# A change to a kernel

A Trainium2 kernel in raw Bass. Each change is traced through the code before it is run; then its result is given, and at the end why.

## The inputs

From the reference program:

~~~python
D_MODEL = 1024
BATCH = 1
SEQ = 1024
DEPTH = 2
DEC_BATCH = 8
DEC_SEQ = 16
PAST_LEN = 128
CHUNK = 64
Q_BLOCK = 128
N_MIXERS = 2
N_MLA = (DEPTH + 1) // 2
N_SB = DEPTH // 2
MLA_HEADS = 8
MLA_NOPE = 128
MLA_ROPE = 64
MLA_V = 128
MLA_Q_LORA = 512
MLA_KV_LORA = 256
MLA_IN = MLA_Q_LORA + MLA_KV_LORA + MLA_ROPE
ROPE_THETA = 10000.0
SB_HEADS = 16
SB_HEAD_DIM = 64
SB_WIDTH = SB_HEADS * SB_HEAD_DIM
D_FF = 4 * D_MODEL
EPS = 1e-6
kernel_name = 'hybrid_mla_stickbreaking_streaming_step'
_drawn_inputs = setup_inputs
def setup_inputs(seed: int = 0) -> dict:
    key = jax.random.key(seed)
    ks = jax.random.split(key, 24)
    f32 = jnp.float32
    def w(k, shape, fan_in):
        return jax.random.normal(k, shape, f32) * (fan_in ** -0.5)
    def gain(k, shape):
        return 1.0 + 0.1 * jax.random.normal(k, shape, f32)
    return {
        'x_prompt': jax.random.normal(ks[0], (BATCH, SEQ, D_MODEL), f32),
        'x_sample': jax.random.normal(ks[1], (DEC_BATCH, DEC_SEQ, D_MODEL), f32),
        'cache_mla_ckv': jax.random.normal(ks[2], (N_MLA, DEC_BATCH, PAST_LEN, MLA_KV_LORA), f32),
        'cache_mla_krope': jax.random.normal(ks[3], (N_MLA, DEC_BATCH, PAST_LEN, MLA_ROPE), f32),
        'cache_sb_k': jax.random.normal(ks[4], (N_SB, DEC_BATCH, PAST_LEN, SB_HEADS, SB_HEAD_DIM), f32),
        'cache_sb_v': jax.random.normal(ks[5], (N_SB, DEC_BATCH, PAST_LEN, SB_HEADS, SB_HEAD_DIM), f32),
        'norm_mix': gain(ks[6], (DEPTH, D_MODEL)),
        'norm_mlp': gain(ks[7], (DEPTH, D_MODEL)),
        'norm_final': gain(ks[8], (D_MODEL,)),
        'mla_w_in': w(ks[9], (N_MLA, D_MODEL, MLA_IN), D_MODEL),
        'mla_g_q': gain(ks[10], (N_MLA, MLA_Q_LORA)),
        'mla_w_qb': w(ks[11], (N_MLA, MLA_Q_LORA, MLA_HEADS * (MLA_NOPE + MLA_ROPE)), MLA_Q_LORA),
        'mla_g_kv': gain(ks[12], (N_MLA, MLA_KV_LORA)),
        'mla_w_kvb': w(ks[13], (N_MLA, MLA_KV_LORA, MLA_HEADS * (MLA_NOPE + MLA_V)), MLA_KV_LORA),
        'mla_w_o': w(ks[14], (N_MLA, MLA_HEADS * MLA_V, D_MODEL), MLA_HEADS * MLA_V),
        'sb_w_in': w(ks[15], (N_SB, D_MODEL, 3 * SB_WIDTH), D_MODEL),
        'sb_w_o': w(ks[16], (N_SB, SB_WIDTH, D_MODEL), SB_WIDTH),
        'mlp_w_up': w(ks[17], (DEPTH, D_MODEL, D_FF), D_MODEL),
        'mlp_w_down': w(ks[18], (DEPTH, D_FF, D_MODEL), D_FF),
    }
def setup_inputs(seed=0):
    import zlib
    import numpy as np
    out = dict(_drawn_inputs(seed))
    spreads = {}
    factors = {'mla_g_q': 3.319}
    for name, (base, spread) in spreads.items():
        noise = np.random.default_rng([zlib.crc32(name.encode()), seed]).standard_normal(out[name].shape)
        drawn = base * np.exp(spread * noise) if base else spread * noise
        out[name] = __import__('jax').numpy.asarray(drawn.astype(out[name].dtype))
    for name, factor in factors.items():
        out[name] = (out[name] * factor).astype(out[name].dtype)
    return out
~~~

## The kernel

This version passes the check below. Parts that the changes do not touch are left out, as marked.

~~~python
from contextlib import ExitStack
import numpy as np
import concourse.bass as bass
from concourse import mybir
F32 = mybir.dt.float32
F32R = mybir.dt.float32r
BF16 = mybir.dt.bfloat16
ACT = mybir.ActivationFunctionType
ALU = mybir.AluOpType
AX = mybir.AxisListType
P = 128
D_MODEL = 1024
KT = D_MODEL // P
SEQ = 1024
DEC_BATCH, DEC_SEQ, PAST = 8, 16, 128
NPT = SEQ // P
# ... lines 17 to 20 left out
QT, CT = Q_LORA // P, KV_LORA // P
MLA_IN = Q_LORA + KV_LORA + ROPE
SB_HEADS, SB_DIM = 16, 64
# ... lines 24 to 31 left out
GQ = 2 * P
def semaphores(nc, names):
    return {n: nc.alloc_semaphore(n) for n in names.split()}
def f32(ap):
    return ap.bitcast(F32)
def product(pe, out, w, m, start, stop):
    pe.matmul(out, w[0], m[0], start=start, stop=False)
    pe.matmul(out, w[0], m[1], start=False, stop=False)
    return pe.matmul(out, w[1], m[0], start=False, stop=stop)
# ... lines 41 to 44 left out
        self.sem, self.credit = nc.alloc_semaphore(name), credit
    def start(self, engine):
        engine.sem_inc(self.sem, self.credit)
    def wait(self, engine, count):
        engine.wait_ge(self.sem, count + self.credit)
def mla_input_stage(nc, io, scratch, raw):
    with nc.cleanup_on_exit(), ExitStack() as ctx:
        def sb(name, shape, dt=F32):
            return ctx.enter_context(nc.sbuf_tensor(name, shape, dt))
# ... lines 54 to 61 left out
        h_t = [[sb(f"a_h{u}{s}", [P, KT, P], F32R) for s in "hl"] for u in range(2)]
# ... lines 63 to 82 left out
        bank = ctx.enter_context(nc.psum_tensor("a_ps", [P, 8, 512], F32))
# ... lines 84 to 225 left out
        def _(pool):
# ... lines 227 to 235 left out
            def weights_rest(n):
                pool.wait_ge(s["a_w_hi"], n + 1)
                raw, hi, lo = pieces[n]
# ... lines 239 to 251 left out
        def _(dve):
# ... lines 253 to 293 left out
            def weights_rest(n):
                dve.wait_ge(s["a_w_hi"], n + 1)
                raw, hi, lo = pieces[n]
# ... lines 297 to 408 left out
def score_columns(q):
# ... lines 410 to 412 left out
    chunks, at = [], first
    while at < first + keys:
        end = min(512 * (at // 512 + 1), first + keys)
        chunks.append((at, end - at, at - first))
        at = end
# ... lines 418 to 424 left out
STEPS = 2 * NPT
# ... lines 426 to 436 left out
def mla_attention_stage(nc, io, scratch, raw):
# ... lines 438 to 443 left out
    with nc.cleanup_on_exit(), ExitStack() as ctx:
        def sb(name, shape, dt=F32):
            return ctx.enter_context(nc.sbuf_tensor(name, shape, dt))
        wq_raw, wkv_raw = raw
        wq = [sb(f"b_wq{s}", [P, QT, 2, NOPE], F32R) for s in "hl"]
        wkv = [sb(f"b_wkv{s}", [P, CT, 2, NOPE + VDIM], F32R) for s in "hl"]
        qn = [sb(f"b_qn{s}", [P, 2, TOK], F32R) for s in "hl"]
        kn = [sb(f"b_kn{s}", [P, 2, SEQ], F32R) for s in "hl"]
        v = [sb(f"b_v{s}", [P, NPT, 2 * VDIM], F32R) for s in "hl"]
        qr = sb("b_qr", [P, 2, SEQ], F32R)
        prob = [sb(f"b_p{u}", [P, SEQ]) for u in range(3)]
        pt = [[sb(f"b_pt{u}{s}", [P, NPT, GQ], F32R) for s in "hl"] for u in range(2)]
        o_st = [sb(f"b_o{u}", [P, GQ]) for u in range(2)]
        stat = sb("b_stat", [P, STEPS, 4])
        bank = ctx.enter_context(nc.psum_tensor("b_ps", [P, 8, 512], F32))
        score = [bank[:, 2 * u:2 * u + 2, :].rearrange("p b c -> p (b c)") for u in range(2)]
        cqT, ckvT, krT, ident = io["cqT"], io["ckvT"], io["krT"], io["ident"]
        def signal(name, credit=0):
            return Signal(nc, name, credit)
# ... lines 463 to 471 left out
        t_done, t_hi, t_lo = signal("b_t"), signal("b_t_hi"), signal("b_t_lo", 3)
# ... lines 473 to 475 left out
        def task_bank(m):
            return bank[:, 4 + m % 3, :]
# ... lines 478 to 520 left out
        def _(act):
            exp_done.start(act)
            o_done.start(act)
            def project_hi(i, n):
# ... lines 525 to 531 left out
                elif n < Q_TASKS + K_TASKS:
                    a, c = (n - Q_TASKS) // 2, (n - Q_TASKS) % 2
                    act.copy(kn[0][:, a, c * 512:(c + 1) * 512], ps).then_inc(proj_hi.sem, 1)
                else:
                    t = 2 * (n - Q_TASKS - K_TASKS)
                    act.copy(v[0][:, t:t + 2, :], ps.rearrange("p (t c) -> p t c", t=2)).then_inc(
                        proj_hi.sem, 1)
            def weights_hi(i):
                wq_in.wait(act, 32 * (i + 1))
                act.copy(wq[0][:], wq_raw[:]).then_inc(w_hi.sem, 1)
                wkv_in.wait(act, 16 * (i + 1))
                act.copy(wkv[0][:], wkv_raw[:]).then_inc(w_hi.sem, 1)
            def body(i, last):
                def exponential(n):
                    first, _, used = score_columns(n % NPT)
                    nbias.wait(act, STEPS * i + n + 1)
                    if n >= 3:
                        t_done.wait(act, T_TASKS * i + tasks_before(n - 2))
# ... lines 550 to 552 left out
                def transposed_hi(n):
                    g, at = n // 2, (n % 2) * P
                    for j, task in enumerate(transpose_tasks(n)):
                        m = tasks_before(n) + j
                        t_done.wait(act, T_TASKS * i + m + 1)
                        pv_done.wait(act, GROUPS * i + g - 1)
                        s0 = task[0][1]
                        act.copy(pt[g % 2][0][:, s0:s0 + len(task), at:at + P],
                                 task_bank(m)[:, 0:len(task) * P].rearrange(
                                     "p (s c) -> p s c", c=P)).then_inc(t_hi.sem, 1)
                def output(g):
                    pv_done.wait(act, GROUPS * i + g + 1)
                    o_out[g % 2].wait(act, 16 * (GROUPS // 2 * i + g // 2))
                    act.copy(o_st[g % 2][:], bank[:, 7, 0:GQ]).then_inc(o_done.sem, 1)
# ... lines 567 to 589 left out
        def _(dve):
# ... lines 591 to 596 left out
            def project_lo(i, n):
# ... lines 598 to 611 left out
                dve.tensor_tensor(out, src, f32(hi), ALU.subtract).then_inc(proj_lo.sem, 1)
            def weights_lo(i):
                w_hi.wait(dve, 2 * i + 1)
                dve.tensor_tensor(wq[1][:], wq_raw[:], f32(wq[0][:]), ALU.subtract).then_inc(w_lo.sem, 1)
                w_hi.wait(dve, 2 * i + 2)
                dve.tensor_tensor(wkv[1][:], wkv_raw[:], f32(wkv[0][:]), ALU.subtract).then_inc(w_lo.sem, 1)
            def body(i, last):
# ... lines 619 to 634 left out
                def transposed_lo(n):
                    g, at = n // 2, (n % 2) * P
                    for j, task in enumerate(transpose_tasks(n)):
                        m = tasks_before(n) + j
                        t_hi.wait(dve, T_TASKS * i + m + 1)
                        s0 = task[0][1]
                        hi, lo = (x[:, s0:s0 + len(task), at:at + P] for x in pt[g % 2])
                        dve.tensor_tensor(lo, task_bank(m)[:, 0:len(task) * P].rearrange(
                            "p (s c) -> p s c", c=P), f32(hi), ALU.subtract).then_inc(t_lo.sem, 1)
# ... lines 644 to 667 left out
        def _(pe):
# ... lines 669 to 694 left out
            def body(i, is_last):
# ... lines 696 to 711 left out
                def transposes(n):
                    normed.wait(pe, STEPS * i + n + 1)
                    for j, task in enumerate(transpose_tasks(n)):
                        m = tasks_before(n) + j
                        t_lo.wait(pe, T_TASKS * i + m - 2)
# ... lines 717 to 719 left out
                        last.then_inc(t_done.sem, 1)
                def values(g):
                    a, last_q = g // 4, 2 * (g % 4) + 1
                    t_lo.wait(pe, T_TASKS * i + tasks_before(2 * g + 2))
# ... lines 724 to 734 left out
                t_lo.wait(pe, T_TASKS * i)
# ... lines 736 to 757 left out
def mla_sample_stage(nc, io, scratch):
    assert (PAST + DEC_SEQ - 1) // CHUNK <= PAST // CHUNK
    with nc.cleanup_on_exit(), ExitStack() as ctx:
        def sb(name, shape, dt=F32):
            return ctx.enter_context(nc.sbuf_tensor(name, shape, dt))
        def signal(name, credit=0):
            return Signal(nc, name, credit)
# ... lines 765 to 778 left out
        bank = ctx.enter_context(nc.psum_tensor("c_ps", [P, 8, 512], F32))
# ... lines 780 to 786 left out
        recip, normed, t_done, t_out = (signal(f"c_{n}") for n in ("rc", "nd", "t", "to"))
# ... lines 788 to 808 left out
        def _(act):
# ... lines 810 to 824 left out
            def exponential(b):
                nbias.wait(act, b + 1)
                if b >= 2:
                    t_done.wait(act, b - 1)
# ... lines 829 to 838 left out
            for b in range(DEC_BATCH):
# ... lines 840 to 843 left out
                t_done.wait(act, b + 1)
                if b >= 2:
                    pv_done.wait(act, b - 1)
                act.copy(pT[b % 2][:, 0, :], bank[:, 4 + b % 2, 0:P]).then_inc(t_out.sem, 1)
                act.copy(pT[b % 2][0:DEC_SEQ, 1, :], bank[0:DEC_SEQ, 4 + b % 2, P:2 * P]).then_inc(
                    t_out.sem, 1)
# ... lines 850 to 888 left out
        def _(pe):
            for j in range(4):
                w_in[j].wait(pe, 16)
                for h in range(2):
                    for k in range(CT):
                        at = (h * CT + k) * P
# ... lines 895 to 921 left out
            def transposes(b):
                normed.wait(pe, b + 1)
                if b >= 2:
                    t_out.wait(pe, 2 * (b - 1))
                pe.transpose(bank[:, 4 + b % 2, 0:P], prob[b % 2][:, 0:PAST], ident[:])
                pe.transpose(bank[0:DEC_SEQ, 4 + b % 2, P:2 * P], prob[b % 2][:, PAST:KEYS],
                             ident[:]).then_inc(t_done.sem, 1)
            def values(b):
                t_out.wait(pe, 2 * (b + 1))
# ... lines 931 to 955 left out
            t_out.wait(pe, 2 * DEC_BATCH)
# ... lines 957 to 963 left out
class NormToFeatures:
    def __init__(self, nc, ctx, name, x, gain, xn, junk, h_t, bank, ident):
        self.x, self.gain, self.xn, self.junk, self.h_t, self.bank = x, gain, xn, junk, h_t, bank
        self.ident = ident
        self.stat = ctx.enter_context(nc.sbuf_tensor(f"{name}_stat", [P, NT, 3], F32))
        self.half = ctx.enter_context(nc.sbuf_tensor(f"{name}_half", [P, 1], F32))
        self.squared, self.mean, self.rs, self.normed, self.turned, self.hi, self.lo, self.half_set = (
            Signal(nc, f"{name}_{n}") for n in ("sq", "mean", "rs", "xn", "xt", "hi", "lo", "half"))
# ... lines 972 to 994 left out
    def pe_transposes(self, pe, t):
        self.normed.wait(pe, t + 1)
        for b in range(2):
            if t >= 2:
                self.lo.wait(pe, 2 * (t - 2) + b + 1)
# ... lines 1000 to 1006 left out
    def act_hi(self, act, t):
        for b in range(2):
            self.turned.wait(act, 2 * t + b + 1)
            act.copy(self.h_t[0][:, 4 * b:4 * b + 4, t * P:(t + 1) * P], self._bank(t, b)).then_inc(
                self.hi.sem, 1)
    def dve_lo(self, dve, t):
        for b in range(2):
            self.hi.wait(dve, 2 * t + b + 1)
            hi, lo = (h[:, 4 * b:4 * b + 4, t * P:(t + 1) * P] for h in self.h_t)
            dve.tensor_tensor(lo, self._bank(t, b), f32(hi), ALU.subtract).then_inc(self.lo.sem, 1)
def tokens_split(nc, ctx, name):
    hi = ctx.enter_context(nc.sbuf_tensor(f"{name}_h", [P, KT, TOK], F32R))
    with nc.sbuf_tensor(f"{name}_raw", [P, KT, TOK], F32) as raw:
        pass
    return raw, (hi, ctx.enter_context(nc.sbuf_tensor(f"{name}_l", [P, KT, TOK], F32R)))
def output_and_mlp_stage(nc, io, scratch, layer, w_o, load_x, tokens, next_gain):
# ... lines 1023 to 1025 left out
    GROUP = TOK // 3
# ... lines 1027 to 1031 left out
    with nc.cleanup_on_exit(), ExitStack() as ctx:
        name = f"m{layer}"
        def sb(n, shape, dt=F32, stack=ctx):
            return stack.enter_context(nc.sbuf_tensor(f"{name}_{n}", shape, dt))
        def signal(n, credit=0):
            return Signal(nc, f"{name}_{n}", credit)
        def split(n, shape, stack=ctx):
# ... lines 1039 to 1048 left out
        u_t = [sb(f"u{s}", [P, CH, TOK], F32R) for s in "hl"]
        with ExitStack() as late:
            gain_2 = sb("gain2", [P, D_MODEL], stack=late)
        w_up = [[sb(f"up0{s}", [P, KT, P], F32R) for s in "hl"]]
        with ExitStack() as early:
            xn = [sb(f"xn{u}", [P, D_MODEL], stack=early) for u in range(2)]
        w_up.append([sb(f"up1{s}", [P, KT, P], F32R) for s in "hl"])
# ... lines 1056 to 1061 left out
        bank = ctx.enter_context(nc.psum_tensor(f"{name}_ps", [P, 8, 512], F32))
# ... lines 1063 to 1080 left out
        def _(sp):
# ... lines 1082 to 1097 left out
            for g in range(2, len(O_PIECES)):
                load_outputs(g)
                if load_x and g == 2:
                    sp.dma_start(x[:, X_FIRST:NPT, :], rows[:, X_FIRST:, :]).then_inc(x_in[1].sem, 16)
            if load_x:
                sp.dma_start(x[:, NPT, :], io["x_sample"].rearrange("b s d -> (b s) d")).then_inc(x_in[2].sem, 16)
# ... lines 1104 to 1125 left out
        def _(act):
            relu_done.start(act)
            def output_hi(t):
# ... lines 1129 to 1131 left out
                act.copy(h_t[0][:, :, cols], o_raw[:, :, cols]).then_inc(o_hi.sem, 1)
            for k in range(KT):
                w_in[k].wait(act, 16)
                act.copy(w_o_t[k][1][0][:], w_o_t[k][0][:]).then_inc(w_hi.sem, 1)
# ... lines 1136 to 1146 left out
            def body(c, last):
                def up_split(j):
                    up_in.wait(act, 16 * (CH * c + j + 1))
                    up_done.wait(act, 3 * (CH * c + j) - 3)
                    act.copy(w_up[j % 2][0][:], up_raw[:]).then_inc(up_hi.sem, 1)
                up_split(0)
                up_split(1)
                for j in range(CH):
                    dn_in.wait(act, 16 * (CH * c + j + 1))
                    dn_done.wait(act, DOWN + DOWN * c)
                    act.copy(w_dn[j][0][:], dn_raw[:]).then_inc(dn_hi.sem, 1)
# ... lines 1158 to 1178 left out
        def _(pool):
# ... lines 1180 to 1183 left out
            for k in range(0, KT, 2):
                w_hi.wait(pool, k + 1)
                raw, (hi, lo) = w_o_t[k]
                pool.tensor_tensor(lo[:], raw[:], f32(hi[:]), ALU.subtract).then_inc(w_lo[0].sem, 1)
            for t in range(NT):
                norm.pool_inverse_rms(pool, t)
            def body(c, last):
                def up_rest(j):
                    up_hi.wait(pool, CH * c + j + 1)
                    pool.tensor_tensor(w_up[j % 2][1][:], up_raw[:], f32(w_up[j % 2][0][:]),
                                       ALU.subtract).then_inc(up_lo.sem, 1)
                up_rest(0)
                up_rest(1)
                for j in range(CH):
                    dn_hi.wait(pool, CH * c + j + 1)
                    pool.tensor_tensor(w_dn[j][1][:], dn_raw[:], f32(w_dn[j][0][:]), ALU.subtract).then_inc(
# ... lines 1200 to 1207 left out
        def _(dve):
# ... lines 1209 to 1211 left out
            def add(t, half, count):
                n = HALVES * t + half
                dn_done.wait(dve, count + n + 1)
# ... lines 1215 to 1217 left out
            def output_lo(t):
                o_hi.wait(dve, t + 1)
                hi, lo = (h[:, :, t * P:(t + 1) * P] for h in h_t)
                dve.tensor_tensor(lo, o_raw[:, :, t * P:(t + 1) * P], f32(hi), ALU.subtract).then_inc(o_lo.sem, 1)
            output_lo(0)
            for k in range(1, KT, 2):
                w_hi.wait(dve, k + 1)
                raw, (hi, lo) = w_o_t[k]
                dve.tensor_tensor(lo[:], raw[:], f32(hi[:]), ALU.subtract).then_inc(w_lo[1].sem, 1)
# ... lines 1227 to 1229 left out
            for t in range(NT + 2):
                if load_x and t in (0, X_FIRST, NPT):
                    x_in[(0, X_FIRST, NPT).index(t)].wait(dve, 16)
# ... lines 1233 to 1241 left out
            def body(c, last):
                for n in range(12):
# ... lines 1244 to 1251 left out
                    dve.tensor_tensor(u_t[1][:, j, cols], sq[n % 2][:], f32(u_t[0][:, j, cols]),
                                      ALU.subtract).then_inc(u_lo.sem, 1)
# ... lines 1254 to 1265 left out
        def _(pe):
            up_done.start(pe)
            dn_done.start(pe)
            def down(t, half, w, weights, count, ready=None):
                n = HALVES * t + half
                added.wait(pe, count + n - 2)
                for j, d in enumerate(weights):
                    if ready:
                        ready(j)
                    last = product(pe, bank[:, 4 + n % 3, :], [u[:, j, t * P:(t + 1) * P] for u in w],
# ... lines 1276 to 1287 left out
            def body(c, last):
                for n in range(12):
# ... lines 1290 to 1292 left out
                    if j == 0:
                        norm.lo.wait(pe, 2 * (NT if g == 2 else NT - 1))
                    for k in range(KT):
                        done = product(pe, bank[:, (n + 2) % 4, 0:GROUP], [w[:, k, :] for w in w_up[j % 2]],
                                       [h[:, k, g * GROUP:(g + 1) * GROUP] for h in h_t], k == 0, k == KT - 1)
                    done.then_inc(up_done.sem, 1)
# ... lines 1299 to 1311 left out
def sb_input_stage(nc, io, scratch, h_t, pair_raw):
    WIDTH = 512
    GROUPS_W = 3 * D_MODEL // WIDTH
    PIECES = 4
    with nc.cleanup_on_exit(), ExitStack() as ctx:
        def sb(name, shape, dt=F32):
            return ctx.enter_context(nc.sbuf_tensor(name, shape, dt))
        def signal(name, credit=0):
            return Signal(nc, name, credit)
        w = []
        for u in range(2 * PIECES):
            hi = sb(f"d_w{u}h", [P, 2, WIDTH], F32R)
            with nc.sbuf_tensor(f"d_w{u}raw", [P, 2, WIDTH], F32) as raw:
# ... lines 1325 to 1327 left out
        bank = ctx.enter_context(nc.psum_tensor("d_ps", [P, 8, 512], F32))
        w_in = [signal(f"d_w_in{u}") for u in range(2 * PIECES)]
        w_hi, w_lo = signal("d_w_hi"), [signal("d_wlo_dve"), signal("d_wlo_pool")]
        done, copied, stored = signal("d_done"), signal("d_copied"), [signal(f"d_st{u}") for u in range(3)]
        raw_in = signal("d_raw")
        TASKS = GROUPS_W * NT
# ... lines 1334 to 1336 left out
        def _(sp):
            def load(n):
                g, j = n // PIECES, n % PIECES
                if g >= 2:
                    done.wait(sp, NT * (g - 1))
                sp.dma_start(w[n % (2 * PIECES)][0][:], io["sb_w_in"][0].rearrange("(k p) n -> p k n", p=P)[
                    :, 2 * j:2 * j + 2, g * WIDTH:(g + 1) * WIDTH]).then_inc(w_in[n % (2 * PIECES)].sem, 16)
            def destination(g, t):
                kind, cols = g // 2, slice((g % 2) * WIDTH, (g % 2 + 1) * WIDTH)
                if kind == 0:
                    rows = scratch["q"]
                else:
                    rows = io[f"new_{'s' if t == NPT else 'p'}_sb_{'k' if kind == 1 else 'v'}"][0].rearrange(
                        "b s h c -> (b s) (h c)")
                    t = 0 if t == NPT else t
# ... lines 1352 to 1354 left out
            for n in range(TASKS):
# ... lines 1356 to 1360 left out
                if n == TASKS - 4:
                    for u in range(3):
                        stored[u].wait(sp, 16 * (TASKS - NT) // 3)
                    for kind in range(3):
                        load_raw_heads(sp, io, scratch, pair_raw, kind, 0, raw_in.sem)
            for u in range(3):
                stored[u].wait(sp, 16 * TASKS // 3)
            raw_in.wait(sp, 16 * sum(RAW_LOADS))
        @block.scalar
        def _(act):
            def weights_hi(n):
                w_in[n % (2 * PIECES)].wait(act, 16 * (n // (2 * PIECES) + 1))
                raw, hi, _ = w[n % (2 * PIECES)]
                act.copy(hi[:], raw[:]).then_inc(w_hi.sem, 1)
            for n in range(PIECES):
                weights_hi(n)
            for n in range(TASKS):
# ... lines 1378 to 1380 left out
                done.wait(act, n + 1)
                if n >= 3:
                    stored[n % 3].wait(act, 16 * (n // 3))
                act.copy(stage[n % 3][:], bank[:, 4 + n % 4, :]).then_inc(copied.sem, 1)
        def weights_rest(engine, n):
            w_hi.wait(engine, n + 1)
            raw, hi, lo = w[n % (2 * PIECES)]
            engine.tensor_tensor(lo[:], raw[:], f32(hi[:]), ALU.subtract).then_inc(w_lo[n % 2].sem, 1)
# ... lines 1389 to 1397 left out
        def _(pe):
            for n in range(TASKS):
# ... lines 1400 to 1402 left out
                for k in range(KT):
# ... lines 1404 to 1407 left out
                    last = product(pe, bank[:, 4 + n % 4, :], [h[:, k, t * P:(t + 1) * P] for h in h_t],
                                   [m[:, k % 2, :] for m in piece], k == 0, k == KT - 1)
                last.then_inc(done.sem, 1)
class SbSchedule:
    PAIRS = SB_HEADS // 2
    PAIR_STEPS = 2 * NPT
    STEPS = 2 * PAIR_STEPS
    PREPARE_TASKS = [(kind, a, 4 * half, 4) for kind in range(2) for a in range(2) for half in range(2)]
    PREPARE_TASKS[-1:] = [(1, 1, 4, 2), (1, 1, 6, 2)]
    PREPARE = len(PREPARE_TASKS)
    PREPARE_AT = (0, 1, 2, 4, 5, 6, 8, 9, 10)
    VALUES_AT = 4
# ... lines 1420 to 1424 left out
    def where(n):
        m = n % SbSchedule.PAIR_STEPS
        return n // SbSchedule.PAIR_STEPS % 2, m // 2 % 2, 2 * (m // 4) + m % 2
    @classmethod
    def tasks(cls, n, last):
        pair, _, q = cls.where(n)
        out = [("weights", t) for t in transpose_tasks(q)]
        m = n % cls.PAIR_STEPS
        if m in cls.PREPARE_AT and not (last and pair == 1):
            out.append(("prepare", cls.PREPARE_AT.index(m)))
        return out
# ... lines 1436 to 1441 stand in the diff
RAW_LOADS = 4, 4, 1
def load_raw_heads(sp, io, scratch, raw, kind, p, done):
    rows = (scratch["q"][0:SEQ, :], *(io[f"new_p_sb_{x}"][0, 0].rearrange("s h c -> s (h c)") for x in "kv"))[kind]
    if kind == 2:
        sp.dma_start(raw[2][:].rearrange("p t a o c -> p t (a o c)"), rows.rearrange("(t p) n -> p t n", p=P)[
            :, :, bass.ds(p * 2 * SB_DIM, 2 * SB_DIM)]).then_inc(done, 16)
        return
    src = rows.rearrange("(t p) (h c) -> p t h c", p=P, h=SB_HEADS)
    for a in range(2):
        for twice in range(2):
            sp.dma_start(raw[kind][:, :, a, twice, :], src[:, :, 2 * p + a, :]).then_inc(done, 16)
def sb_attention_stage(nc, io, scratch, raw):
# ... lines 1454 to 1459 stand in the diff
        def signal(name, credit=0):
# ... lines 1461 to 1484 stand in the diff
        def task_bank(m):
            return bank[:, 4 + m % 3, :]
        def operand(pair, index):
            kind, a, tile, tiles = S.PREPARE_TASKS[index]
            cols = slice(tile * P, (tile + tiles) * P)
            if kind == 0:
                q = q_st[pair][:, a, cols]
                return q, q[SB_DIM:P, :], slice(SB_DIM, P)
            hi, lo = (k[:, a, cols] for k in k_tt[pair])
            return hi, lo, slice(0, P)
# ... lines 1495 to 1500 left out
        def _(sp):
            def load_queries_keys(p):
                for kind in range(2):
                    load_raw_heads(sp, io, scratch, raw, kind, p, raw_in[kind].sem)
            def load_values(p):
                load_raw_heads(sp, io, scratch, raw, 2, p, v_in.sem)
            def store(i, g):
                o_done.wait(sp, S.GROUPS * i + g + 1)
                cols = slice((g % 4) * GQ, (g % 4 + 1) * GQ)
                sp.dma_start(scratch["oT"][2 * i + g // 4, :, cols], o_st[g % 2][:]).then_inc(
                    o_out[g % 2].sem, 16)
            def body(i, last):
                for pair in range(2):
# ... lines 1514 to 1520 stand in the diff
                                pair * S.PAIR_STEPS + S.PREPARE_AT[-1] + 1))
                            load_queries_keys(2 * i + pair + 2)
            for x in o_out:
                x.start(sp)
            for x, loads in zip(arrived, RAW_LOADS):
# ... lines 1526 to 1532 stand in the diff
                x.wait(sp, 16 * BODIES * S.GROUPS // 2)
        @block.scalar
        def _(act):
# ... lines 1536 to 1541 stand in the diff
                s_done.wait(act, S.STEPS * i + n + 1)
                scanned.wait(act, S.STEPS * i + n - 1)
                act.activation(keep[n % 2][:, 0:used], z, ACT.Sigmoid, scale=-SB_SCALE).then_inc(kept.sem, 1)
                if n >= 4:
                    t_done.wait(act, S.PREPARE + TASKS * i + S.before(n - 3, last))
# ... lines 1547 to 1558 stand in the diff
                    m = S.before(n, last) + j
                    t_done.wait(act, S.PREPARE + TASKS * i + m + 1)
                    if kind == "prepare":
                        prepare_hi(1 - S.where(n)[0], task, m)
# ... lines 1563 to 1571 stand in the diff
                act.copy(o_st[g % 2][:], bank[:, 7, 0:GQ]).then_inc(o_done.sem, 1)
            def step(i, n, last):
                if not (last and n + S.AHEAD >= S.STEPS):
# ... lines 1575 to 1581 stand in the diff
                    if not (last and m >= S.STEPS):
                        step(i, m, last)
                    if n % 4 == 3:
                        output(i, n // 4)
                    if not (last and m >= S.STEPS):
                        transposed_hi(i, m, last)
            for m in range(S.PREPARE):
# ... lines 1589 to 1597 stand in the diff
                step(0, n, False)
                transposed_hi(0, n, False)
            bodies(act, body)
        @block.gpsimd
        def _(pool):
            weighted.start(pool)
            def weigh(i, n):
                used = (S.where(n)[2] + 1) * P
# ... lines 1606 to 1611 left out
                for n in range(S.STEPS):
                    if not (last and n + S.AHEAD >= S.STEPS):
                        weigh(i, n + S.AHEAD)
            for n in range(S.AHEAD):
                weigh(0, n)
            bodies(pool, body)
# ... lines 1618 to 1632 stand in the diff
                weighted.wait(dve, S.STEPS * i + n - 1)
                dve.tensor_tensor_scan(rest[n % 2][:, SEQ - used:SEQ][:, ::-1], keep[n % 2][:, 0:used][:, ::-1],
                                       zero[:].broadcast_to([P, used]), 1.0, ALU.mult, ALU.add).then_inc(
                                           scanned.sem, 1)
            def prepare_lo(pair, index, m):
# ... lines 1638 to 1671 stand in the diff
        @block.tensor
        def _(pe):
            pv_done.start(pe)
            ident = io["ident"]
# ... lines 1676 to 1683 stand in the diff
                    for k in k_tt[pair]:
                        pe.matmul(score[n % 2][:, at:at + width], q_st[pair][:, a, q * P:(q + 1) * P],
                                  k[:, a, key:key + width], start=k is k_tt[pair][0],
                                  stop=k is k_tt[pair][1] and key + width < used)
                end = first + used
                pe.matmul(score[n % 2][:, end - P:end], io["ident16"][:], io["causal_mask"][:, 0:P],
                          start=False, stop=True).then_inc(s_done.sem, 1)
            def prepare(p, index, m):
                kind, a, tile, tiles = S.PREPARE_TASKS[index]
                raw_in[kind].wait(pe, 64 * (p + 1))
                for c in range(tiles):
                    last = pe.transpose(task_bank(m)[:, c * P:(c + 1) * P],
                                        raw[kind][:, tile + c, a, :, :].rearrange("p i c -> p (i c)"),
                                        ident[:])
                last.then_inc(t_done.sem, 1)
            def transposes(i, n, last):
# ... lines 1700 to 1706 stand in the diff
                    for c, (k, _) in enumerate(task):
                        t = pe.transpose(task_bank(m)[:, c * P:(c + 1) * P],
                                         take[n % 4][:, k * P:(k + 1) * P], ident[:])
                    t.then_inc(t_done.sem, 1)
# ... lines 1711 to 1727 stand in the diff
                    scores(i, n + S.AHEAD + 1)
                if not (last and n >= S.STEPS):
                    transposes(i, n, last)
            def body(i, last):
                for n in range(S.STEPS):
# ... lines 1733 to 1739 stand in the diff
                prepare(0, m, m)
            for n in range(S.AHEAD + 1):
                scores(0, n)
            for n in range(S.VALUES_LAG):
                step(0, n, False)
            bodies(pe, body)
def sb_sample_stage(nc, io, scratch):
    PAIRS = SB_HEADS // 2
    HALF = PAIRS // 2
    STEPS = 2 * DEC_BATCH
    ROWS = 2 * DEC_SEQ
    with nc.cleanup_on_exit(), ExitStack() as ctx:
        def sb(name, shape, dt=F32):
            return ctx.enter_context(nc.sbuf_tensor(name, shape, dt))
        def signal(name, credit=0):
            return Signal(nc, name, credit)
# ... lines 1756 to 1769 left out
        bank = ctx.enter_context(nc.psum_tensor("f_ps", [P, 8, 512], F32))
# ... lines 1771 to 1773 left out
        zeroed, const_done = signal("f_zeroed"), signal("f_const")
# ... lines 1775 to 1778 left out
        t_done, t_out, pv_done, o_out, stored = (signal(f"f_{n}") for n in ("t", "to", "pv", "oo", "st"))
# ... lines 1780 to 1801 left out
        def _(act):
            zeroed.wait(act, 2)
            for j in range(2):
                qt_done.wait(act, j + 1)
                for c in range(HALF):
                    for a in range(2):
                        rows, at = slice(a * SB_DIM, (a + 1) * SB_DIM), (2 * c + a) * DEC_SEQ
                        act.copy(q_z[rows, :, j * HALF + c, at:at + DEC_SEQ],
                                 bank[rows, j, c * P:(c + 1) * P].rearrange("p (b q) -> p b q", b=DEC_BATCH)
                                 ).then_inc(q_out.sem, 1)
            def past_keys(b):
                for j in range(2):
# ... lines 1814 to 1816 left out
                    act.copy(keysT[b % 2][:, j * HALF:(j + 1) * HALF, 0:PAST], bank[:, j, :].rearrange(
                        "p (a c) -> p a c", a=HALF)).then_inc(kt_past.sem, 1)
            def sigmoids(n):
                z = bank[:, 2 + n % 2, 0:KEYS]
                s_done.wait(act, n + 1)
                if n >= 2:
                    scanned.wait(act, n - 1)
                    t_done.wait(act, n - 1)
# ... lines 1825 to 1828 left out
            for n in range(STEPS):
# ... lines 1830 to 1834 left out
                t_done.wait(act, n + 1)
                if n >= 2:
                    pv_done.wait(act, n - 1)
                act.copy(wT[n % 2][:, 0, :], bank[:, 4 + n % 2, 0:P]).then_inc(t_out.sem, 1)
                act.copy(wT[n % 2][0:DEC_SEQ, 1, :], bank[0:DEC_SEQ, 4 + n % 2, P:2 * P]).then_inc(t_out.sem, 1)
        @block.vector
        def _(dve):
            dve.memset(q_z[:, DEC_BATCH // 2:], 0.0).then_inc(zeroed.sem, 1)
            for x in rest:
                dve.memset(x[:, KEYS:KEYS + 1], 1.0).then_inc(const_done.sem, 1)
            dve.memset(zero[:], 0.0).then_inc(const_done.sem, 1)
            const_done.wait(dve, 3)
# ... lines 1847 to 1856 left out
            def output(n):
                b, half = n // 2, n % 2
                pv_done.wait(dve, n + 1)
                for a in range(2):
                    rows = slice(a * SB_DIM, (a + 1) * SB_DIM)
# ... lines 1862 to 1884 left out
        def _(pe):
# ... lines 1886 to 1904 left out
            def scores(n):
# ... lines 1906 to 1911 left out
                for c in range(HALF):
                    pair = half * HALF + c
                    pe.matmul(z, q_z[:, b, pair, :], keysT[b % 2][:, pair, :], start=c == 0, stop=False)
                pe.matmul(z[:, PAST:KEYS], io["ident16"][:], io["causal_mask"][:, P:P + DEC_SEQ],
                          start=False, stop=True).then_inc(s_done.sem, 1)
            def transposes(n):
                weighted.wait(pe, n + 1)
                if n >= 2:
                    t_out.wait(pe, 2 * (n - 1))
                pe.transpose(bank[:, 4 + n % 2, 0:P], take[n % 2][:, 0:PAST], ident[:])
                pe.transpose(bank[0:DEC_SEQ, 4 + n % 2, P:2 * P], take[n % 2][:, PAST:KEYS],
                             ident[:]).then_inc(t_done.sem, 1)
            def values(n):
                b, half = n // 2, n % 2
                t_out.wait(pe, 2 * (n + 1))
                if n >= 2:
                    o_out.wait(pe, 2 * (n - 1))
                for c in range(HALF):
                    pair, cols = half * HALF + c, slice(c * ROWS, (c + 1) * ROWS)
                    out = bank[:, 6 + n % 2, cols]
                    pe.matmul(out, cache_v[:, b, pair, :], wT[n % 2][:, 0, cols], start=True, stop=False)
                    last = pe.matmul(out, new_v[:, b, pair, :], wT[n % 2][0:DEC_SEQ, 1, cols],
# ... lines 1934 to 1949 left out
def build(nc, io):
    with ExitStack() as ctx:
        def sb(name, shape, dt=F32):
            return ctx.enter_context(nc.sbuf_tensor(name, shape, dt))
# ... lines 1954 to 1957 left out
        scratch = {
            "qr": nc.dram_tensor("scratch_qr", (HEADS, P, TOK), F32, kind="Internal").ap(),
            "oT": nc.dram_tensor("scratch_oT", (KT, P, TOK), F32, kind="Internal").ap(),
# ... lines 1961 to 2021 left out
    for name, shape in _OUTS:
# ... lines 2023 to 2026 left out
~~~

## The check

Each version is built for the chip and then run in the instruction-level simulator with its race detector on. The run must end, and the outputs must be finite and agree with the reference within bounds. A version can fail by a data race, a semaphore race, a deadlock, NaN or inf, wrong values, a read of memory that it has not written, or a refusal by the build. The simulator fills memory that was never written with NaN and refuses most reads of bytes that still belong to an earlier tile. The race detector takes semaphore waits and drains, with what follows from them, as order. Queue order serves between TensorE's matmuls and transposes, except in the row-tile case below; on another engine it does not order a compute instruction's write after an earlier compute instruction's read, whatever the distance. It also counts as data races, when nothing orders them, two engines on one PSUM bank and 32-partition quadrant, reads included; two matmuls from different row tiles of one tiling mode into one bank and quadrant; and two Pool instructions in which different Q7 cores both read or both write the same 16 partitions, the cores being counted from each operand's start partition. A wait on an engine's compute instruction covers its earlier compute instructions. Most reads of SBUF or PSUM bytes last written under another tensor's name are refused, padding included.

## Change 1, to the kernel above

~~~diff
--- before.py
+++ after.py
@@ -1436,6 +1436,10 @@
     @classmethod
     def before(cls, n, last=False):
         return sum(len(cls.tasks(m, last)) for m in range(n))
+    @classmethod
+    def prepared(cls, index, last=False):
+        kinds = [kind for m in range(cls.STEPS) for kind, _ in cls.tasks(m, last)]
+        return kinds[:max(index, 0)].count("prepare")
 def raw_heads(nc, ctx, name):
     return [ctx.enter_context(nc.sbuf_tensor(f"{name}_raw_{x}", [P, NPT, 2, n, SB_DIM], F32))
             for x, n in (("q", 2), ("k", 2), ("v", 1))]
@@ -1454,6 +1458,7 @@
     S = SbSchedule
     BODIES = S.PAIRS // 2
     TASKS = S.before(S.STEPS)
+    PREPARED = S.prepared(TASKS)
     with nc.cleanup_on_exit(), ExitStack() as ctx:
         def sb(name, shape, dt=F32):
             return ctx.enter_context(nc.sbuf_tensor(name, shape, dt))
@@ -1461,24 +1466,24 @@
             return Signal(nc, name, credit)
         q_st = [sb(f"e_q{u}", [P, 2, SEQ], F32R) for u in range(2)]
         k_tt = [[sb(f"e_k{u}{s}", [P, 2, SEQ], F32R) for s in "hl"] for u in range(2)]
-        v = [[sb(f"e_v{u}{s}", [P, NPT, 3 * SB_DIM], F32R) for s in "hl"] for u in range(2)]
+        v = [sb(f"e_v{u}", [P, NPT, 3 * SB_DIM]) for u in range(2)]
         raw_heads(nc, ctx, "e")
         v_raw = raw[2][:, :, :, 0, :]
         keep = [sb(f"e_u{u}", [P, SEQ]) for u in range(2)]
         take = [sb(f"e_b{u}", [P, SEQ]) for u in range(4)]
         rest = [sb(f"e_r{u}", [P, SEQ + 1]) for u in range(2)]
-        pt = [[sb(f"e_pt{u}{s}", [P, NPT, GQ], F32R) for s in "hl"] for u in range(2)]
+        pt = [sb(f"e_pt{u}", [P, NPT, GQ]) for u in range(2)]
         o_st = [sb(f"e_o{u}", [P, GQ]) for u in range(2)]
         zero = sb("e_zero", [P, 1])
         bank = ctx.enter_context(nc.psum_tensor("e_ps", [P, 8, 512], F32))
         score = [bank[:, 2 * u:2 * u + 2, :].rearrange("p b c -> p (b c)") for u in range(2)]
         raw_in = [signal(f"e_{x}_in") for x in "qk"]
-        v_in, v_hi, v_lo = (signal(f"e_v_{x}") for x in ("in", "hi", "lo"))
+        v_in, v_out = (signal(f"e_v_{x}") for x in ("in", "out"))
         arrived = [*raw_in, v_in]
         s_done = signal("e_s")
         kept, taken = signal("e_kept", 2), signal("e_taken", 2)
         scanned, weighted = signal("e_scan", 2), signal("e_weighted", 2)
-        t_done, t_hi, t_lo = signal("e_t"), signal("e_t_hi"), signal("e_t_lo", 3)
+        t_done, t_out, t_lo = signal("e_t"), signal("e_t_out", 3), signal("e_t_lo")
         pv_done, o_done = signal("e_pv", 2), signal("e_o", 1)
         const_done = signal("e_const")
         o_out = [signal(f"e_o_out{u}", 16) for u in range(2)]
@@ -1514,7 +1519,7 @@
                     for g in range(4):
                         store(i, 4 * pair + g)
                         if g == 1 and not last:
-                            v_lo.wait(sp, 2 * i + pair + 2)
+                            v_out.wait(sp, 2 * i + pair + 2)
                             load_values(2 * i + pair + 2)
                         if g == 2 and not last:
                             t_done.wait(sp, S.PREPARE + TASKS * i + S.before(
@@ -1526,7 +1531,7 @@
                 sp.sem_inc(x.sem, 16 * loads)
             t_done.wait(sp, S.PREPARE)
             load_queries_keys(1)
-            v_lo.wait(sp, 1)
+            v_out.wait(sp, 1)
             load_values(1)
             bodies(sp, body)
             for x in o_out:
@@ -1536,6 +1541,7 @@
             kept.start(act)
             taken.start(act)
             o_done.start(act)
+            t_out.start(act)
             def weights(i, n, last=False):
                 first, _, used = score_columns(S.where(n)[2])
                 z = score[n % 2][:, first:first + used]
@@ -1547,12 +1553,12 @@
                 act.activation(take[n % 4][:, 0:used], z, ACT.Sigmoid, scale=SB_SCALE).then_inc(taken.sem, 1)
             def prepare_hi(pair, index, m):
                 hi = operand(pair, index)[0]
-                act.copy(hi, task_bank(m)[:, 0:hi.shape[1]]).then_inc(t_hi.sem, 1)
-            def values_hi(p, pair):
+                act.copy(hi, task_bank(m)[:, 0:hi.shape[1]]).then_inc(t_out.sem, 1)
+            def values_in(p, pair):
                 v_in.wait(act, 16 * (p + 1))
                 pv_done.wait(act, S.UNITS // 2 * (p - 1))
-                act.copy(v[pair][0][:].rearrange("p t (b c) -> p t b c", b=3)[:, :, ::2, :],
-                         v_raw).then_inc(v_hi.sem, 1)
+                act.copy(v[pair][:].rearrange("p t (b c) -> p t b c", b=3)[:, :, ::2, :],
+                         v_raw).then_inc(v_out.sem, 1)
             def transposed_hi(i, n, last):
                 unit, at = n // 2, (n % 2) * P
                 for j, (kind, task) in enumerate(S.tasks(n, last)):
@@ -1563,9 +1569,9 @@
                         continue
                     pv_done.wait(act, S.UNITS * i + unit - 1)
                     s0 = task[0][1]
-                    act.copy(pt[unit % 2][0][:, s0:s0 + len(task), at:at + P],
+                    act.copy(pt[unit % 2][:, s0:s0 + len(task), at:at + P],
                              task_bank(m)[:, 0:len(task) * P].rearrange("p (s c) -> p s c", c=P)).then_inc(
-                                 t_hi.sem, 1)
+                                 t_out.sem, 1)
             def output(i, g):
                 pv_done.wait(act, S.UNITS * i + 2 * g + 2)
                 o_out[g % 2].wait(act, 16 * (S.GROUPS // 2 * i + g // 2))
@@ -1575,7 +1581,7 @@
                     weights(i, n + S.AHEAD, last)
                 pair, m = S.where(n)[0], n % S.PAIR_STEPS
                 if m == S.VALUES_AT and not (last and pair == 1):
-                    values_hi(2 * i + pair + 1, 1 - pair)
+                    values_in(2 * i + pair + 1, 1 - pair)
             def body(i, last):
                 for n in range(S.STEPS):
                     m = n + S.OUTPUT_LAG
@@ -1589,9 +1595,9 @@
                 t_done.wait(act, m + 1)
                 prepare_hi(0, m, m)
             v_in.wait(act, 16)
-            const_done.wait(act, 4)
-            act.copy(v[0][0][:].rearrange("p t (b c) -> p t b c", b=3)[:, :, ::2, :],
-                     v_raw).then_inc(v_hi.sem, 1)
+            const_done.wait(act, 2)
+            act.copy(v[0][:].rearrange("p t (b c) -> p t b c", b=3)[:, :, ::2, :],
+                     v_raw).then_inc(v_out.sem, 1)
             for n in range(S.AHEAD):
                 weights(0, n)
             for n in range(S.OUTPUT_LAG):
@@ -1618,15 +1624,14 @@
         @block.vector
         def _(dve):
             scanned.start(dve)
-            t_lo.start(dve)
-            for x in (*v[0], *v[1]):
-                dve.memset(f32(x[:, :, SB_DIM:2 * SB_DIM]), 0.0).then_inc(const_done.sem, 1)
-            for x in (*pt[0], *pt[1]):
-                dve.memset(f32(x[:, 0, 0:P]), 0.0).then_inc(const_done.sem, 1)
+            for x in v:
+                dve.memset(x[:, :, SB_DIM:2 * SB_DIM], 0.0).then_inc(const_done.sem, 1)
+            for x in pt:
+                dve.memset(x[:, 0, 0:P], 0.0).then_inc(const_done.sem, 1)
             for x in rest:
                 dve.memset(x[:, SEQ:SEQ + 1], 1.0).then_inc(const_done.sem, 1)
             dve.memset(zero[:], 0.0).then_inc(const_done.sem, 1)
-            const_done.wait(dve, 11)
+            const_done.wait(dve, 7)
             def scan(i, n):
                 used = (S.where(n)[2] + 1) * P
                 kept.wait(dve, S.STEPS * i + n + 1)
@@ -1638,34 +1643,20 @@
                 hi, lo, rows = operand(pair, index)
                 dve.tensor_tensor(lo, task_bank(m)[rows, 0:hi.shape[1]], f32(hi[rows, :]), ALU.subtract).then_inc(
                     t_lo.sem, 1)
-            def values_lo(p, pair):
-                v_hi.wait(dve, p + 1)
-                hi, lo = (x[:].rearrange("p t (b c) -> p t b c", b=3)[:, :, ::2, :] for x in v[pair])
-                dve.tensor_tensor(lo, v_raw, f32(hi), ALU.subtract).then_inc(v_lo.sem, 1)
-            def transposed_lo(i, n, last):
-                unit, at = n // 2, (n % 2) * P
+            def prepare_tasks(i, n, last):
                 for j, (kind, task) in enumerate(S.tasks(n, last)):
                     m = S.before(n, last) + j
-                    t_hi.wait(dve, S.PREPARE + TASKS * i + m + 1)
                     if kind == "prepare":
+                        t_out.wait(dve, S.PREPARE + TASKS * i + m + 1)
                         prepare_lo(1 - S.where(n)[0], task, m)
-                        continue
-                    s0 = task[0][1]
-                    hi, lo = (x[:, s0:s0 + len(task), at:at + P] for x in pt[unit % 2])
-                    dve.tensor_tensor(lo, task_bank(m)[:, 0:len(task) * P].rearrange(
-                        "p (s c) -> p s c", c=P), f32(hi), ALU.subtract).then_inc(t_lo.sem, 1)
             def body(i, last):
                 for n in range(S.STEPS):
                     if not (last and n + S.AHEAD >= S.STEPS):
                         scan(i, n + S.AHEAD)
-                    pair, m = S.where(n)[0], n % S.PAIR_STEPS
-                    if m == S.VALUES_AT and not (last and pair == 1):
-                        values_lo(2 * i + pair + 1, 1 - pair)
-                    transposed_lo(i, n, last)
+                    prepare_tasks(i, n, last)
             for m in range(S.PREPARE):
-                t_hi.wait(dve, m + 1)
+                t_out.wait(dve, m + 1)
                 prepare_lo(0, m, m)
-            values_lo(0, 0)
             for n in range(S.AHEAD):
                 scan(0, n)
             bodies(dve, body)
@@ -1676,8 +1667,7 @@
             def scores(i, n):
                 pair, a, q = S.where(n)
                 if n % S.PAIR_STEPS == 0:
-                    last_task = S.before((n - S.PAIR_STEPS) + S.PREPARE_AT[-1] + 1) if n else 0
-                    t_lo.wait(pe, S.PREPARE + TASKS * i + last_task)
+                    t_lo.wait(pe, S.PREPARE + PREPARED * i + (S.PREPARE if n == S.PAIR_STEPS else PREPARED if n else 0))
                 taken.wait(pe, S.STEPS * i + n - 1)
                 first, chunks, used = score_columns(q)
                 for at, width, key in chunks:
@@ -1700,7 +1690,8 @@
                 weighted.wait(pe, S.STEPS * i + n + 1)
                 for j, (kind, task) in enumerate(S.tasks(n, last)):
                     m = S.before(n, last) + j
-                    t_lo.wait(pe, S.PREPARE + TASKS * i + m - 2)
+                    t_out.wait(pe, S.PREPARE + TASKS * i + m - 2)
+                    t_lo.wait(pe, S.PREPARE + PREPARED * i + S.prepared(m - 2, last))
                     if kind == "prepare":
                         prepare(2 * i + n // S.PAIR_STEPS + 1, task, m)
                         continue
@@ -1711,17 +1702,16 @@
             def values(i, unit, last):
                 g, a, pair = unit // 2, unit % 2, unit // (S.UNITS // 2)
                 last_q = 2 * (g % 4) + 1
-                t_lo.wait(pe, S.PREPARE + TASKS * i + S.before(2 * unit + 2, last))
+                t_out.wait(pe, S.PREPARE + TASKS * i + S.before(2 * unit + 2, last))
                 if unit % (S.UNITS // 2) == 0:
-                    v_lo.wait(pe, 2 * i + pair + 1)
+                    v_out.wait(pe, 2 * i + pair + 1)
                 if a == 0:
                     o_done.wait(pe, S.GROUPS * i + g)
                 order = [(last_q, 0)] + [(k, k + 1) for k in range(last_q)]
                 for k, slot in order:
-                    done = product(pe, bank[:, 7, 0:GQ],
-                                   [x[:, k, a * SB_DIM:a * SB_DIM + P] for x in v[pair]],
-                                   [x[:, slot, :] for x in pt[unit % 2]], a == 0 and k == last_q,
-                                   a == 1 and k == last_q - 1)
+                    done = pe.matmul(bank[:, 7, 0:GQ], v[pair][:, k, a * SB_DIM:a * SB_DIM + P],
+                                     pt[unit % 2][:, slot, :], start=a == 0 and k == last_q,
+                                     stop=a == 1 and k == last_q - 1)
                 done.then_inc(pv_done.sem, 1)
             def step(i, n, last):
                 if not (last and n + S.AHEAD + 1 >= S.STEPS):
@@ -1733,7 +1723,7 @@
                     step(i, n + S.VALUES_LAG, last)
                     if n % 2 == 1:
                         values(i, n // 2, last)
-            const_done.wait(pe, 11)
+            const_done.wait(pe, 7)
             for m in range(S.PREPARE):
                 if m >= 3:
                     t_lo.wait(pe, m - 2)
~~~

### Trace

1. Hunks in order.
 - `SbSchedule` gains `prepared(index, last)`, a count of prepare tasks in a prefix.
 - A constant `PREPARED` appears.
 - `v` and `pt` shrink from hi/lo F32R pairs to single F32 tensors `e_v{u}` and `e_pt{u}`.
 - `v_hi`/`v_lo` become `v_out`. `t_hi` becomes `t_out` (credit 3), and `t_lo` loses its credit.
 - SP waits on `v_out`.
 - ACT starts `t_out`, and `values_in` writes `v`. `transposed_hi` writes `pt`, and `const_done` becomes 2.
 - DVE has four fewer memsets and waits for 7. `values_lo` and the weight half of `transposed_lo` go.
 - PE has new `t_lo` counts in `scores` and `transposes`, `t_out` and `v_out` waits in `values`, and one matmul in place of `product`.

2. Constants. DVE increments `const_done` for two `v`, two `pt`, two `rest` and one `zero`, which makes 7. Both `const_done.wait(dve, 7)` and `const_done.wait(pe, 7)` match. ACT's wait for 2 covers both `v` memsets, issued first on DVE. The `v` copy writes columns 0:64 and 128:192 (`::2` of three blocks), and the memset writes 64:128, so all 192 columns are written under the new names before PE reads them. For `pt`, `[:, 0, 0:P]` is the memset part. An even q has no slot 0 in the pairing `(last_q, 0)`, so that zero block serves it, as `values` needs.

3. Operands. `pe.matmul(bank[:, 7, 0:GQ], v[...], pt[...])` has F32 on both sides, 128 stationary columns and 256 moving columns. The output is 1 KiB in one bank. The Trainium skill's PSUM page limits one output to one bank and gives `start` the role of clearing bits. Start is true only for a=0, k=last_q, and a=1 accumulates on the same columns. With last_q=1 the order is k=1, then k=0; with last_q=7 it is 7, 0..6. Stop is at a=1, k=last_q-1, which is the last in both. Precision is not lowered by dropping the split on this operand pair. SBUF use falls, so no sum is needed.

4. Values buffer. `values_in` for p waits for `v_in` and for `pv_done` at 8(p-1), if a pair has 8 units; that protects the buffer of p-2. `v_out` counts 1 in the preamble, then p+1. PE's first unit of a pair waits `2*i + pair + 1`, which equals p+1. SP waits 1 before loading p=1 and `2*i+pair+2` before loading p=2i+pair+2. ACT is now the only reader of `v_raw`, so its increment frees the raw buffer fully.

5. Task counts. `PREPARE_TASKS` has 8 entries, with the last replaced by two, so `PREPARE` is 9 and `PREPARED` is 18. If a weight task holds at most four blocks, q=0..7 give 1,1,1,1,2,2,2,2 tasks, twice per pair, so 24 + 9 = 33 per pair and `TASKS` = 66. Both 9 and 66 are multiples of 3, so banks 4..6 rotate across bodies. ACT increments `t_out` once per task of either kind, so its numbering is the old `t_hi` one. DVE increments `t_lo` only for prepares: 9 in the preamble, then 9 per pair.

6. Does DVE read a bank together with ACT? `prepare_tasks` waits `t_out` at PREPARE + TASKS*i + m + 1, the ACT copy of that same task. ACT's next copies are in other banks until PE rewrites this one. The preamble waits m+1, and PE there waits `t_lo` at m-2 with credit 0. For m=3 that is 1, the DVE read of task 0; for m=8 it is 6. DVE follows ACT, so both readers are covered.

7. `scores` waits. n=0, i=0: 9. n=16: 9 + 18i + 9, all prepares of pair 1's operands. n=32 (next body's first, issued from body i): 9 + 18i + 18. Each is the exact number of low parts issued up to step 10 of the relevant pair. For n=16 in the last body, pair 0 still prepares nine, so the wait is reachable.

8. Bank reuse in `transposes`. Task m overwrites the bank of m-3, so the first m-2 tasks must be evacuated. `t_out` at m-2 covers ACT. `t_lo` needs the prepares in that prefix. Body start: m=0 gives `max(index, 0)` = 0, so all previous prepares are awaited. Those end at step 10 of a pair, so no cycle arises. Middle: step 2 of pair 0 has its weight task at m=4; m-2=2 covers tasks 0 and 1, and task 1 is a prepare, giving 1. Exact. Last body, pair 1: `last` drops its prepares in both counts.

9. Overflow: `body` on PE calls `step(i, n + S.VALUES_LAG, last)`, so n reaches 32 when not last, and goes beyond it if the lag is above 1. There m = 66+j and so on, but `prepared` builds `kinds` over `range(cls.STEPS)` only. Can a prepare be missed? Step 32 holds tasks 66 (weights) and 67 (prepare); step 33 holds 68 and 69. For m=69 the prefix is 67 tasks, 0..66, whose prepares number 18, and the truncated list gives 18. Exact so far. Step 34 holds m=70, which reuses the bank of 67, a prepare: prefix 68 should give 19, and the list gives 18. DVE's read of 67 would then be unordered against the transpose.

10. Is step 34 issued from the earlier body? Only if `VALUES_LAG` is 3 or more. That constant is in omitted lines. Bounds from the code: with a lag of 4, at odd n the transposes of n+4 could wait for ACT's copy in step n+3, unit n//2+2. That copy needs `values(n//2)`, placed after, so the passing code would hang. Lags 1 to 3 remain. For a lag of 3, no other chain helps: `weighted` for step 34 rests on `scan(34)`, which DVE issues before `prepare_tasks(32)` when AHEAD is at least 2. With 1 or 2 the truncated list is exact.

11. `values` ordering. `t_out` at before(2*unit+2) covers both steps' ACT copies. ACT's rewrite of `pt[unit % 2]` waits `pv_done` at unit-1, which is the last use by unit-2. No DVE access to `pt` remains after the memset, so the removed `t_lo` wait protected nothing still present.

12. Removed DVE work. `keep`, `take` and `rest` are guarded by `scanned`, `weighted`, `taken` and `t_done`, not by the removed subtracts. Rewrites of `q_st` and `k_tt` follow PE's prepare transposes, queued after the old pair's scores. `t_out.start(act)` precedes ACT's other work, so the credit arrives without a dependency.

13. Weighing. All printed counts agree. The riskiest access is the transpose into a bank whose prepare DVE still reads, closed by `t_lo.wait(pe, S.PREPARE + PREPARED * i + S.prepared(m - 2, last))`. That line is exact inside a body and for two steps past its end. A lag of three would make it a data race. No printed line establishes that lag, and nothing else fails, so a pass is the forecast, with a race as the alternative.

Verdict before the run: it passes the check (chance of passing: 67 in 100).

### Result

The version failed with a data race.

~~~text
RaceCondition: Single-core race (core 0)
WRITE(e_u0) without proper synchronization with prior op WRITE(d_raw_k) that updates e_k_in to 80, but this WRITE only waited on e_k_in >= 64 since its last clear or decrement (153 increments before that are not counted). The prior op is SDMA packets on HWDGE queue of SP (qSPDynamicHW) engines 0,1,2,3,4,5,6,7,8,9,10,11,12,13,14,15 (#287 on engine 0).
Prior Instruction I-9741 :  SP DMACopy out=[dt.float32@d_raw_k_set:[[2048, 128], [256, 8], [1, 64]]] in=[dt.float32@new_p_sb_k_set+128:[[1024, 128], [131072, 8], [1, 64]]] queue=qSPDynamicHW mode=Copy oob_is_err=True cce_op=AluOpType.bypass single_packet=False ant_dge_precooked=True  update:S[e_k_in]+=16
Current Instruction I-9927 : ACT Activation wait:S[e_scan]>=1 out=[dt.float32@e_u0_set:[[1024, 128], [1, 128]]] in=[dt.float32@e_ps_set:[[4096, 128], [1, 128]], 0, -0.125, 0] func=ActivationFunctionType.Sigmoid  update:S[e_kept]++1
~~~

## Trying a fix

ACT's first Sigmoid into `keep[0]` (`e_u0`) hits bytes that SP still loads as `d_raw_k`: the copy taking `e_k_in` from 64 to 80 is the first key load for p=1. The stage reads `raw` handed over from the previous stage, and `raw_heads(nc, ctx, "e")` only reserves their bytes, so it must fall on the same addresses. By the printed shapes, `q_st` and `k_tt` take 48 KiB per partition and the old `v` 24 KiB, so the reservation began at 72 KiB. The new `v` line takes 12 KiB and moves it to 60 KiB. `e_u0` then starts at 80 KiB, likely exactly where `d_raw_k` stays. A repair can restore the lost 12288 bytes before `raw_heads`; a wait would not stop the overwriting. Separately, `prepared` truncates at `STEPS` (steps 9 and 10), so its range is extended too.

~~~diff
--- before.py
+++ after.py
@@ -1439,5 +1439,5 @@
     @classmethod
     def prepared(cls, index, last=False):
-        kinds = [kind for m in range(cls.STEPS) for kind, _ in cls.tasks(m, last)]
+        kinds = [kind for m in range(cls.STEPS + cls.PAIR_STEPS) for kind, _ in cls.tasks(m, last)]
         return kinds[:max(index, 0)].count("prepare")
 def raw_heads(nc, ctx, name):
@@ -1468,4 +1468,5 @@
         k_tt = [[sb(f"e_k{u}{s}", [P, 2, SEQ], F32R) for s in "hl"] for u in range(2)]
         v = [sb(f"e_v{u}", [P, NPT, 3 * SB_DIM]) for u in range(2)]
+        sb("e_hold", [P, 2, NPT, 3 * SB_DIM])
         raw_heads(nc, ctx, "e")
         v_raw = raw[2][:, :, :, 0, :]
~~~

`e_hold` is 12288 bytes, so the reservation and `keep`, `take` and `rest` return to their former addresses, clear of the handed-over buffers. The total stays 16 KiB below the passing version because `pt` is halved. The longer `kinds` list leaves `PREPARED` at 18 and only adds counts past step 32, where DVE work does not depend on those transposes. A separate fault in the unsplit operands or new waits could have been hidden, but none shows in the printed code. Chance of passing: 86 in 100.

The patched version passed the check.

The run confirms that holding 12288 bytes before `raw_heads` cures the overlap; the patched version was not run on a chip. It gives up the 12 KiB per partition that halving `v` saved. The longer range in `prepared` was not tested alone, so no second fault is proven: it matters only if `VALUES_LAG` is 3, and that value is in left-out lines. Counted from `q_st`, the handed-over key buffer spans 80 to 88 KiB and the value buffer 88 to 92 KiB, so in the failing version `e_u1` (84 to 88 KiB) and `e_b0` (88 to 92 KiB) lay on handed-over bytes as well; the spacer moves them off too.

## Why change 1 failed

The deciding rule is matching addresses: a reservation whose result is discarded protects passed-in buffers only while it still lies over their bytes, and here, where its size is exactly theirs, the bytes allocated ahead of it must keep their sum. It comes from the code and the message. Before the change the larger `v` kept that sum. A chip would be harmed (not run): the bytes are really shared, and a DMA has no order without its completion semaphore, says the Trainium skill's DMA page.

The trace in hindsight. Step 3 went wrong: "SBUF use falls, so no sum is needed." It treated allocation as a capacity question and assumed that a smaller `v` moves nothing important. The hunk's context prints `raw_heads(nc, ctx, "e")` with no assignment, directly after `v`, and then `v_raw = raw[2][:, :, :, 0, :]` from the argument. A discarded allocation beside a passed-in buffer shows that position matters.

Step 4's claim that ACT's increment "frees the raw buffer fully", and step 12's that `keep` and `take` are guarded, considered only accesses under those names. None of those waits protects a buffer that shares their bytes. Step 13 carried the error on with "nothing else fails": it named the transpose into a bank as the riskiest access and never weighed the addresses.

Steps 9 and 10 raised a second race, through `prepared` stopping at `STEPS`, if `VALUES_LAG` were 3. The failing run reported a different race, and the patched version changed that range together with the spacer, so the runs leave the question open. The task counts themselves recount correctly.

To carry over. When a change shrinks or removes tensors allocated before a call whose result is discarded, while the stage uses buffers passed in from outside, add up the bytes ahead of that call and check that the reservation still covers those buffers.
